# A change to a kernel

A Trainium2 kernel in raw Bass. Each change is traced through the code before it is run; then its result is given, and at the end why.

## The inputs

From the reference program:

~~~python
D_MODEL = 1024
BATCH = 1
SEQ = 128
DEPTH = 2
DEC_BATCH = 1
DEC_SEQ = 256
PAST_LEN = 128
GRID_W = 64
HEAD_DIM = 64
A_HEADS = 4
A_KV = 2
WINDOW = 128
B_HEADS = 4
B_KV = 2
Q_BLOCK = 128
ROPE_THETA = 10000.0
ROPE_QUARTER = HEAD_DIM // 4
SSM_HEADS = 8
SSM_HEAD_DIM = 64
D_SSM = SSM_HEADS * SSM_HEAD_DIM
SSM_GROUPS = 2
SSM_STATE = 64
CONV_W = 3
CHUNK = 128
XBC_DIM = D_SSM + 2 * SSM_GROUPS * SSM_STATE
D_MIX = A_HEADS * HEAD_DIM + B_HEADS * HEAD_DIM + D_SSM
IN_SIZES = (A_HEADS * HEAD_DIM, A_KV * HEAD_DIM, A_KV * HEAD_DIM,
            B_HEADS * HEAD_DIM, B_KV * HEAD_DIM, B_KV * HEAD_DIM,
            D_SSM, XBC_DIM, 2 * SSM_HEADS)
D_IN = (A_HEADS + 2 * A_KV + B_HEADS + 2 * B_KV) * HEAD_DIM + D_SSM + XBC_DIM + 2 * SSM_HEADS
N_EGROUPS = 4
EXPERTS_PER_GROUP = 4
N_EXPERTS = N_EGROUPS * EXPERTS_PER_GROUP
TOP_K_IN_GROUP = 2
D_EXPERT = 256
EPS = 1e-6
kernel_name = 'hymba_prefix_diffusion_step'
f32 = jnp.float32
~~~

The reference program's inputs, by name, type and shape:

~~~text
x_prompt: float32 [1, 128, 1024]
x_sample: float32 [1, 256, 1024]
cache_a_k: float32 [1, 2, 128, 2, 64]
cache_a_v: float32 [1, 2, 128, 2, 64]
cache_b_k: float32 [1, 2, 128, 2, 64]
cache_b_v: float32 [1, 2, 128, 2, 64]
state_ssm_fwd: float32 [1, 2, 8, 64, 64]
state_ssm_bwd: float32 [1, 2, 8, 64, 64]
c: float32 [1, 1024]
c_ctx: float32 [1024]
norm1_g: float32 [2, 1024]
norm2_g: float32 [2, 1024]
final_norm_g: float32 [1024]
w_ada: float32 [2, 1024, 6144]
b_ada: float32 [2, 6144]
w_in: float32 [2, 1024, 2320]
a_sink: float32 [2, 4]
q_norm_g: float32 [2, 64]
k_norm_g: float32 [2, 64]
conv_w: float32 [2, 3, 768]
conv_b: float32 [2, 768]
dt_bias: float32 [2, 2, 8]
a_log: float32 [2, 2, 8]
d_skip: float32 [2, 8]
ssm_norm_g: float32 [2, 512]
w_out: float32 [2, 1024, 1024]
w_router_group: float32 [2, 1024, 4]
b_router_group: float32 [2, 4]
w_router_expert: float32 [2, 1024, 16]
b_router_expert: float32 [2, 16]
w_gate: float32 [2, 16, 1024, 256]
w_up: float32 [2, 16, 1024, 256]
w_down: float32 [2, 16, 256, 1024]
~~~

## The kernel

This version passes the check below. Parts that the changes do not touch are left out, as marked.

~~~python
from contextlib import ExitStack
import numpy as np
import concourse.bass as bass
from concourse import mybir
from concourse.alu_op_type import AluOpType as ALU
ACT = mybir.ActivationFunctionType
F32 = mybir.dt.float32
F32R = mybir.dt.float32r
BF16 = mybir.dt.bfloat16
I32 = mybir.dt.int32
AX = mybir.AxisListType
P = 128
DEPTH, D, SEQ, DEC = 2, 1024, 128, 256
KD = D // P
TILES = (SEQ + DEC) // P
TOK = TILES * P
HD = 64
NH, NKV = 4, 2
SH, SG, DS = 8, 2, 512
XBC, DT = 768, 16
D_IN = 2320
OFF_B, OFF_Z, OFF_XBC, OFF_DT = 512, 1024, 1536, 2304
# ... lines 23 to 27 left out
PIECE = 2048
RING = 8
# ... lines 30 to 35 stand in the diff
T_DTB, T_AL, T_DSK, T_SINK, T_BG, T_BE, T_GQK = 0, 16, 32, 40, 44, 48, 64
N_TAB = T_GQK + 6 * HD
# ... lines 38 to 58 left out
    key = np.arange(DEC)[None, :]
# ... lines 60 to 81 left out
def parameters(i):
# ... lines 83 to 87 left out
    h0 = t[:, AT_H0:].reshape(P, DEPTH, 2, 2 * P)
    for l in range(DEPTH):
        for name, at in (("dt_bias", T_DTB), ("a_log", T_AL), ("d_skip", T_DSK), ("a_sink", T_SINK),
                         ("b_router_group", T_BG), ("b_router_expert", T_BE)):
# ... lines 92 to 106 left out
HEADS = [(m, t, kv, i) for m, t in BLOCKS for i in range(2) for kv in range(NKV)]
PAIRS = len(HEADS) // 2
# ... lines 109 to 130 left out
def moe_steps(p):
# ... lines 132 to 135 left out
    for e in range(NE + 1):
# ... lines 137 to 142 left out
        if e:
            s += [("down", p, e - 1)] + unit("down", e - 1)
    return s + [("scatter", p)]
def more_steps():
    return [s for p in range(1, TILES) for s in moe_steps(p)]
def layer_steps(l):
# ... lines 149 to 159 stand in the diff
    at = heads.index(("scores", 3))
    heads[at:at] = [("ssm_off", 2)]
    at = heads.index(("scores", 4))
    heads[at:at] = [("wsplit", 0)]
    at = heads.index(("scores", 2))
    heads[at:at] = [("turn_qk", 2)]
    rest = ada[6:8] + [("ada_turn", l, 1)] + ada[8:14]
# ... lines 167 to 178 left out
def build(nc, a, a_out):
    PASSES = TILES
    pieces = []
# ... lines 182 to 184 left out
    for l in range(DEPTH):
        first_late = None
        for s in STEPS[l]:
            if s == ("scores", 0):
                first_late = len(pieces)
            if s[0] == "xbc":
                if l == 0:
                    pieces.append(("first", 0, 0))
                for i in range(KD // 2):
# ... lines 194 to 200 stand in the diff
                pieces.append(("wout", l, s[1]))
            elif s[0] == "wout":
                pieces += [("wout", l, i) for i in (2, 3)]
            elif s[0] in ("gua", "gub", "down"):
                pieces.append((s[0], l, *s[1:]))
        late.update(pieces[first_late:])
# ... lines 207 to 214 stand in the diff
    loads = [0] * RING
    held = [{} for _ in range(DEPTH)]
    for n, key in enumerate(pieces):
        if key in late:
            layer = 0 if n < pieces.index(("xbc", 1, 0)) else 1
            if not held[layer]:
                held[layer] = {b: last_key[b] for b in range(HELD)}
            slots = range(HELD, RING)
            last_use[0:HELD] = [n + 0.1 * (b + 1) for b in range(HELD)]
# ... lines 224 to 230 stand in the diff
        for n, key in enumerate(more_pieces):
            key = (key[0], l, *key[1:])
            place[key], in_slot[key] = HELD + n % (RING - HELD), n // (RING - HELD) + 1
    with ExitStack() as ctx:
        def sb(name, shape, dt=F32, c=ctx):
            return c.enter_context(nc.sbuf_tensor(name, shape, dt))[:]
# ... lines 237 to 245 left out
            return more
        xT = sb("xT", [P, KD, TOK])
# ... lines 248 to 253 stand in the diff
        const = sb("const", [P, N_CONST])
        pcol = sb("pcol", [P, N_PCOL])
# ... lines 256 to 278 left out
        with mix:
            row = sb("row", [P, TILES, 1024], c=mix)
# ... lines 281 to 283 left out
            with ExitStack() as after_scan:
                o_lo = sb("o_lo", [P, 4, TOK], F32R, c=after_scan)
# ... lines 286 to 292 stand in the diff
            xs = sb("xs", [P, DS], c=mix)
            xdd = sb("xdd", [P, 2, SH, HD], c=mix)
            bro = sb("bro", [P, P], c=mix)
            dtx = sb("dtx", [P, 2, TILES, SH], c=mix)
            dtd = sb("dtd", [P, TILES, SH], c=mix)
            skip = sb("skip", [P, TILES, SH], c=mix)
# ... lines 299 to 320 left out
        with moe:
            splits.append(sb("split2", [P, 2, PIECE], F32R, c=moe))
            h_hi = sb("h_hi", [P, TILES, KD, P], F32R, c=moe)
# ... lines 324 to 342 left out
        ring_full = [sem(f"ring{b}_full") for b in range(RING)]
# ... lines 344 to 353 left out
        sig, per = {}, {}
        dve_steps, act_steps, pool_steps = counter(), counter(), counter()
# ... lines 356 to 362 stand in the diff
        more_full = [[sem(f"more{l}_bank{b}_full") for b in range(8)] for l in range(DEPTH)]
        more_read = [[sem(f"more{l}_bank{b}_read") for b in range(8)] for l in range(DEPTH)]
        more_ring = [{b: sem(f"more{l}_ring{b}_full") for b in range(HELD, RING)} for l in range(DEPTH)]
# ... lines 366 to 370 left out
        release, used_count = {}, counter()
# ... lines 372 to 380 left out
        def fill(key, b=None):
            if b is None:
                turn[0] = (turn[0] + 1) % 7
                b = turn[0]
            n_reads, n_fills = (more_reads[key[1]], more_fills[key[1]]) if more(key) else (reads, fills)
            before = n_reads[b]
            n_reads[b] += 1
            n_fills[b] += 1
            uses[key], read_at[key] = (b, n_fills[b]), n_reads[b]
            return read_sem(key), before
# ... lines 391 to 394 left out
        def bank(key):
            return psum[:, uses[key][0], :]
        def filled(key):
            return full_sem(key), 1
        def full(key):
            return full_sem(key), uses[key][1]
        def was_read(key):
            return read_sem(key), 1
        def taken(key):
            return read_sem(key), read_at[key]
        def landed(key):
            return (more_ring[key[1]] if more(key) else ring_full)[place[key]], 16 * in_slot[key]
        def slot(key):
            return ring[:, place[key], :]
        def modulated(l, n, c):
            at = 2 * l + n
            if at in (0, 2 * DEPTH):
                return sig["h"], (20 if at else 0) + c + 1
            return (sig["h_by_act"], 4 * (at - 1) + c // 2 + 1) if c % 2 else (sig["h"], KD + 4 * (at - 1) + c // 2 + 1)
        def used(key):
            release[key] = (pieces_used, used_count())
            return pieces_used, 1
        def unit_key(l, p, n):
            return (UNITS[n][0], l, p, UNITS[n][1])
        def spent(key):
            if more(key):
                done[key] = (more_units[key[1]], more_units_count[key[1]]())
# ... lines 422 to 427 stand in the diff
            key = ("xg", l, p, t, i)
            eng.wait_ge(*full(key))
            copy(xg[i][:, :, t, :], bank(key).rearrange("p (g s) -> p g s", g=NG)).then_inc(*was_read(key))
# ... lines 431 to 440 left out
        def _(pe):
            ident = c_("ident")
            def ada(l, t, k):
                key = ("ada", l, t)
                pe.wait_ge(*landed(("ada", l, t, k)))
                w = slot(("ada", l, t, k))
                if k == 0:
                    pe.wait_ge(*fill(key, 7))
# ... lines 449 to 452 left out
                if k == KD - 1:
                    last.then_inc(*filled(key))
                    used_with(("ada", l, t, k), key)
                else:
                    last.then_inc(*used(("ada", l, t, k)))
# ... lines 458 to 476 left out
            def first(j):
# ... lines 478 to 498 left out
            def moe(l, kind, arg):
# ... lines 500 to 539 left out
                elif kind in ("gua", "gub"):
# ... lines 541 to 550 left out
                    hi, lo = (splits[n % SPLITS][:, i, :].rearrange("p (t f) -> p t f", t=4) for i in range(2))
# ... lines 552 to 572 left out
                elif kind == "down":
# ... lines 574 to 578 left out
                    hi, lo = (splits[n % SPLITS][:, i, :].rearrange("p (f n) -> p f n", f=2) for i in range(2))
# ... lines 580 to 612 left out
            for l in range(DEPTH):
                for step in STEPS[l]:
# ... lines 615 to 623 left out
                    elif kind == "xbc":
                        pe.wait_ge(*fill(("dt", l)))
                        dtd = bank(("dt", l))
                        for i in range(KD // 2):
                            pe.wait_ge(*landed(("xbc", l, i)))
                            w = slot(("xbc", l, i))[:, 0:2 * (XBC + DT)].rearrange("p (k n) -> p k n", k=2)
                            for kk in range(2):
                                k = 2 * i + kk
                                pe.wait_ge(*modulated(l, 0, k))
# ... lines 633 to 636 left out
                                if k == KD - 1:
                                    last.then_inc(*filled(("dt", l)))
                                for c in range(6):
                                    if k == 0:
                                        pe.wait_ge(*fill(("xbc", l, c)))
# ... lines 642 to 647 left out
                                    if k == KD - 1:
                                        last.then_inc(*filled(("xbc", l, c)))
                            if i < KD // 2 - 1:
                                last.then_inc(*used(("xbc", l, i)))
                            else:
                                used_with(("xbc", l, i), ("xbc", l, 5))
# ... lines 654 to 685 stand in the diff
                        pe.wait_ge(*taken(("row", l, m, 0)))
                        pe.wait_ge(*taken(("row", l, m, 1)))
                        for t in range(2):
                            pe.wait_ge(*fill(("qkT", l, m, t)))
                            dst = bank(("qkT", l, m, t))
                            for i in range(3):
                                at = t * OFF_B + i * P
                                last = pe.transpose(dst[:, i * P:(i + 1) * P], row[:, m, at:at + P], ident)
                            last.then_inc(*filled(("qkT", l, m, t)))
                    elif kind == "ssm_in":
                        m = arg[0]
                        tok = slice(m * P, (m + 1) * P)
                        pe.wait_ge(sig["xbc_silu"], per["xbc_silu"] * l + 6)
                        pe.wait_ge(*fill(("xs", l, m)))
# ... lines 700 to 702 left out
                        last.then_inc(*filled(("xs", l, m)))
                        pe.wait_ge(*fill(("bg", l, m)))
                        dst = bank(("bg", l, m))
                        pe.transpose(dst[:, 0:P], xbc[:, 4, tok], ident)
                        for g in range(2):
                            if g:
                                pe.wait_ge(*fill(("bg1", l, m)))
# ... lines 710 to 712 left out
                            last.then_inc(*filled(("bg1" if g else "bg", l, m)))
                        if m == 0:
                            pe.wait_ge(sig["da"], per["da"] * l + 1)
                            pe.wait_ge(*fill(("cum", l)))
# ... lines 717 to 779 left out
                    elif kind == "scores":
# ... lines 781 to 790 left out
                        dsts = [bank(("scores", l, 2 * v + kv)) for kv in range(NKV)]
# ... lines 792 to 821 left out
                    elif kind == "values":
# ... lines 823 to 829 left out
                        for c in range(chunks):
                            for kv in range(NKV):
                                at = t * OFF_B + 384 + kv * HD
# ... lines 833 to 846 left out
                    elif kind == "wout":
                        for n, (half, part) in enumerate(OUT_UNITS):
                            pe.wait_ge(sig["mlo"], per["mlo"] * l + n + 1)
                            if half == 0:
# ... lines 851 to 853 left out
                                else:
                                    pe.wait_ge(sig["olo"], per["olo"] * l + 1)
                            hi, lo = out_parts(n)
                            a_hi, a_lo = (m_hi, m_lo) if part else (o_hi, o_lo)
                            for c in range(4 * half, 4 * half + 4):
                                cols = slice((c % 4) * P, (c % 4 + 1) * P)
                                if part:
                                    pe.wait_ge(*fill(("wout", l, c)))
# ... lines 862 to 867 left out
                                if not part:
                                    last.then_inc(*filled(("wout", l, c)))
                            if part:
                                last.then_inc(out_spent, 1)
                    elif kind == "router":
                        n = NG + NE
                        pe.wait_ge(par_in, 16)
                        pe.wait_ge(*fill(("logitsT", l)))
                        dst = bank(("logitsT", l))
                        for k in range(KD):
                            pe.wait_ge(*modulated(l, 1, k))
                            last = pe.matmul(dst[0:n, 0:TOK], wr[:, l, k, :], hT[:, k, :],
                                             start=(k == 0), stop=(k == KD - 1))
                        last.then_inc(*filled(("logitsT", l)))
                        pe.wait_ge(*taken(("logitsT", l)))
                        pe.wait_ge(*fill(("logits", l)))
                        dst = bank(("logits", l))
                        for m in range(TILES):
# ... lines 886 to 891 stand in the diff
                            pe.wait_ge(*fill(("hrow", l, m, half)))
# ... lines 893 to 896 left out
                            last.then_inc(*filled(("hrow", l, m, half)))
                    elif kind == "rank":
                        pe.wait_ge(sig["goh"], per["goh"] * l + 1)
                        pe.wait_ge(*fill(("rank", l)))
# ... lines 901 to 908 left out
                        last.then_inc(*filled(("rank", l)))
# ... lines 910 to 926 left out
        def _(sp):
# ... lines 928 to 930 left out
            def load(key):
                dst = slot(key)
                kind, l, at = key[0], key[1], key[2:]
                if kind == "first":
                    src = a["first"][at[0]]
                elif kind == "ada":
# ... lines 937 to 947 stand in the diff
                    src = a["w_down"][l, at[1]].rearrange("(f p) n -> p f n", p=P)
                    dst = dst.rearrange("p (f n) -> p f n", f=2)
                else:
                    src = a["w_gu"][l, at[1], 0 if kind == "gua" else 1]
                sp.dma_start(dst, src).then_inc(landed(key)[0], 16)
            until_experts = pieces[0:pieces.index(("gua", 0, 0, 0))]
            for n, key in enumerate(pieces):
                if n == 3:
                    sp.dma_start(const, a["const"]).then_inc(const_in, 16)
# ... lines 957 to 962 stand in the diff
                    sp.wait_ge(*done["down", 0, 0, NE - 1])
                load(key)
                l = key[1]
                if key != ("down", l, 0, NE - 1):
# ... lines 967 to 969 left out
                with sp.If(over != 0):
                    for former in pieces[n - (RING - HELD) + 1:n + 1]:
                        sp.wait_ge(*release[former])
                    for i, extra in enumerate(more_pieces):
                        extra = (extra[0], l, *extra[1:])
                        if i >= RING - HELD:
                            former = more_pieces[i - (RING - HELD)]
                            sp.wait_ge(*release[(former[0], l, *former[1:])])
                        load(extra)
                    sp.wait_ge(*done["down", l, PASSES - 1, NE - 1])
            for c in range(0, KD, 2):
                sp.wait_ge(*modulated(DEPTH, 0, c + 1))
                sp.dma_start(a_out[0][:, c:c + 2, :], hT[:, c:c + 2, :]).then_inc(y_out, 16)
# ... lines 983 to 986 left out
        def _(act):
# ... lines 988 to 991 left out
            def ada(l, t):
# ... lines 993 to 995 left out
                act.copy(ada_rows, src).then_inc(*was_read(key))
            def out_hi(l, n):
                act.wait_ge(*landed(("wout", l, n)))
                if n == 0:
                    for former in held[l].values():
                        act.wait_ge(*release[former])
# ... lines 1002 to 1004 left out
                    act.wait_ge(out_spent, 2 * l + 1)
# ... lines 1006 to 1011 stand in the diff
                        ins = act.activation(ud[:, 1, d, h, :], c_(tri), ACT.Copy,
# ... lines 1013 to 1025 left out
            def norm(l, n):
# ... lines 1027 to 1032 left out
                at = 2 * l + n
                if at in (0, 2 * DEPTH):
                    return
                for c in range(1, KD, 2):
                    if c < 4:
                        act.wait_ge(sig["hx"], 2 * at)
# ... lines 1039 to 1044 left out
            def moe(l, kind, arg):
# ... lines 1046 to 1082 left out
                elif kind == "turn_hid":
# ... lines 1084 to 1087 left out
                    act.copy(hidT[:, e % 2, :], src[:, 0:2 * P]).then_inc(raised("hthi", l, p), 1)
                elif kind == "down":
                    p, e = arg
                    if e % EPG == EPG - 1:
                        g = e // EPG
                        for half in range(2):
                            act.wait_ge(*full(("yg", l, p, g, half)))
                            src = bank(("yg", l, p, g, half))
                            act.copy(y_hi[:, g, half * 512:(half + 1) * 512], src).then_inc(raised("yhi", l, p), 1)
# ... lines 1097 to 1099 left out
            for l in range(DEPTH):
                for step in STEPS[l]:
                    kind, arg = step[0], step[1:]
                    if kind == "norm":
# ... lines 1104 to 1110 left out
                        if not (l or arg[0]):
                            for j in range(KD):
                                key = ("first", 0, j)
                                act.wait_ge(*full(key))
# ... lines 1115 to 1120 stand in the diff
                            act.activation(a_exp, tab[:, :, T_AL:T_AL + DT], ACT.Exp).then_inc(setup_act, 1)
# ... lines 1122 to 1147 stand in the diff
                        act.activation(nrm[:, 8:14], nrm[:, 0:6], ACT.Ln, bias=eps_col, scale=1.0 / HD).then_inc(act_step, 1)
                        act.wait_ge(act_step, act_steps())
                        act.activation(nrm[:, 16:22], nrm[:, 8:14], ACT.Exp, scale=-0.5).then_inc(sig["brs"], 1)
                        if m == 0:
                            act.wait_ge(sig["prep"], per["prep"] * l + 1)
# ... lines 1153 to 1155 left out
                    elif kind == "turn_qk":
                        m = arg[0]
                        for t in range(2):
# ... lines 1159 to 1161 left out
                            act.copy(qkT[:, 3 * t:3 * t + 3, m * P:(m + 1) * P], src).then_inc(*was_read(key))
                    elif kind == "ssm_in":
# ... lines 1164 to 1170 left out
                        act.copy(xs, src).then_inc(*was_read(key))
                        if m:
                            act.wait_ge(*taken(("seg", l, m - 1, 1)))
                        else:
# ... lines 1175 to 1177 left out
                            act.activation(ex.rearrange("p k d m h -> p (k d m h)"), src, ACT.Exp).then_inc(*was_read(key))
# ... lines 1179 to 1290 left out
        def _(dve):
# ... lines 1292 to 1304 left out
            def ada(l, t):
# ... lines 1306 to 1329 left out
            def first(j):
# ... lines 1331 to 1340 left out
            def norm(l, n):
# ... lines 1342 to 1350 left out
                for c0, c1 in ((0, 1), (1, 4), (4, KD)) if l or n else ((0, 1), (1, KD)):
                    src = bank(key)[:, 0:TOK].unsqueeze(1).to_broadcast((P, c1 - c0, TOK))
                    ins = tt(hT[:, c0:c1, :], xT[:, c0:c1, :], src, ALU.mult)
                    if c1 == KD:
                        ins.then_inc(*was_read(key))
                        dve.wait_ge(*taken(key))
                    elif l or n:
                        ins.then_inc(sig["hx"], 1)
                        dve.wait_ge(sig["hx"], 2 * (2 * l + n - 1) + (1 if c0 == 0 else 2))
# ... lines 1360 to 1362 left out
                    for c in range(c0, c1):
# ... lines 1364 to 1367 left out
                        for j, part in ((0, slice(0, P)), (1, slice(P, TOK))):
                            ins = ts(hT[:, c, part], hT[:, c, part], amul[:, l, n, c, j:j + 1],
                                     mods[:, l, (SH1, SH2)[n] + c, j:j + 1], ALU.mult, ALU.add)
                        ins.then_inc(sig["h"], 1)
            def out_lo(l, n):
# ... lines 1373 to 1378 stand in the diff
                for j, part in ((0, slice(0, P)), (1, slice(P, TOK))):
                    ins = stt(xT[:, c, part], src[:, part], mods[:, l, gate + c, j:j + 1], xT[:, c, part],
                              ALU.mult, ALU.add)
                ins.then_inc(*was_read(key))
# ... lines 1383 to 1411 left out
            def moe(l, kind, arg):
# ... lines 1413 to 1436 left out
                elif kind == "split":
                    p, n = arg
                    dve.wait_ge(raised("whi", l, p), times("whi", l, p, n + 1))
                    hi, lo = splits[n % SPLITS][:, 0, :], splits[n % SPLITS][:, 1, :]
                    tt(lo, slot(unit_key(l, p, n)), hi.bitcast(F32), ALU.subtract).then_inc(raised("wlo", l, p), 1)
                elif kind == "turn_hid":
# ... lines 1443 to 1445 left out
                    tt(hidT_lo[:, e % 2, :], bank(key)[:, 0:2 * P], hidT[:, e % 2, :].bitcast(F32), ALU.subtract)\
                        .then_inc(*was_read(key))
                elif kind == "down":
                    p, e = arg
                    if e % EPG == EPG - 1:
                        g = e // EPG
                        for half in range(2):
                            key = ("yg", l, p, g, half)
                            part = slice(half * 512, (half + 1) * 512)
                            dve.wait_ge(raised("yhi", l, p), times("yhi", l, p, 2 * g + half + 1))
                            tt(y_lo[:, g, part], psum[:, uses[key][0], :],
                                             y_hi[:, g, part].bitcast(F32), ALU.subtract).then_inc(*was_read(key))
# ... lines 1458 to 1460 left out
            for l in range(DEPTH):
                for step in STEPS[l]:
                    kind, arg = step[0], step[1:]
                    if kind == "flag":
                        continue
                    if kind == "norm":
# ... lines 1467 to 1472 stand in the diff
                            dve.tensor_copy(ident_b, c_("ident"))
                            dve.tensor_copy(sides[:, 0, :], c_("after"))
                            dve.tensor_copy(sides[:, 1, :], c_("before"))
# ... lines 1476 to 1484 left out
                        tt(dtw[:, 0, :].rearrange("p (m n) -> p m n", n=DT),
                                         src[:, 0:TILES * DT].rearrange("p (m n) -> p m n", n=DT), bias, ALU.add).then_inc(*was_read(key))
                        dve.wait_ge(*taken(key))
                        stt(dtw[:, 1, :], dtw[:, 0, :], -1.0, dtw[:, 0, :], ALU.mult, ALU.min).then_inc(sig["dt_na"], 1)
                        for c in range(6):
# ... lines 1490 to 1494 left out
                            ts(xbc[:, c, :], src[:, 0:TOK], cw[1], cb, ALU.mult, ALU.add).then_inc(dve_step, 1)
                            dve.wait_ge(dve_step, dve_steps())
                            for b0, b1 in ((0, P), (P, TOK)):
                                ins = stt(xbc[:, c, b0 + 1:b1], src[:, b0:b1 - 1], cw[0], xbc[:, c, b0 + 1:b1],
                                          ALU.mult, ALU.add)
                            ins.then_inc(dve_step, 1)
                            dve.wait_ge(dve_step, dve_steps())
# ... lines 1502 to 1507 stand in the diff
                        dve.wait_ge(dve_step, dve_steps())
                        tt(dtw[:, 3, :], dtw[:, 1, :], dtw[:, 3, :], ALU.subtract)
# ... lines 1510 to 1520 left out
                        stt(dav, dts, -1.0, a_exp[:, l, :].unsqueeze(1).to_broadcast((P, TILES, DT)),
                                         ALU.mult, ALU.mult).then_inc(sig["da"], 1)
                        dve.wait_ge(sig["da"], per["da"] * l + 1)
                        dve.tensor_copy(da_hi, dav).then_inc(dve_step, 1)
# ... lines 1525 to 1530 stand in the diff
                        dve.wait_ge(*taken(("row", l, m, 1)))
                        b6 = row[:, m, OFF_B:OFF_B + 6 * HD]
# ... lines 1533 to 1548 left out
                        ins.then_inc(sig["prep"], 1)
                    elif kind == "ssm_in":
# ... lines 1551 to 1570 left out
                        for g in range(2):
                            key = ("bg1" if g else "bg", l, m)
                            src = both[g]
                            part = cbw[:, 4 * g:4 * g + 4, :]
# ... lines 1575 to 1585 left out
                    elif kind == "ssm_y":
# ... lines 1587 to 1592 left out
                        if m:
# ... lines 1594 to 1596 left out
                            for g in range(2):
                                part = slice(64 * g, 64 * g + 64)
# ... lines 1599 to 1755 left out
                    elif kind == "h_lo":
                        for m in range(TILES):
                            for half in range(2):
# ... lines 1759 to 1762 left out
                                part = slice(64 * half, 64 * half + 64)
# ... lines 1764 to 1800 left out
        def _(pool):
# ... lines 1802 to 1804 left out
            for l in range(DEPTH):
                for step in STEPS[l]:
# ... lines 1807 to 1810 left out
                    if m:
                        pool.wait_ge(*full(("seg", l, m - 1, 1)))
# ... lines 1813 to 1823 left out
                    pool.wait_ge(sig["skip"], per["skip"] * l + m + 1)
                    xh = xs.rearrange("p (h n) -> p h n", h=SH)
                    tt(yx.rearrange("p (h n) -> p h n", h=SH), xh,
                                    skip[:, m, :].unsqueeze(2).to_broadcast((P, SH, HD)), ALU.mult).then_inc(sig["yx"], 1)
                    if m:
                        pool.wait_ge(*full(("state", l, m - 1)))
# ... lines 1830 to 1836 stand in the diff
    from concourse.bass_utils import run_bass_kernel_spmd as run
    nc = bacc.Bacc("TRN2", target_bir_lowering=False, num_devices=1)
    host = {n: np.asarray(v) for n, v in inputs.items()}
    arrays = {n: np.ascontiguousarray(host[n]) for n in _WEIGHTS}
    arrays["const"] = constants()
    arrays["w_gu"] = np.ascontiguousarray(np.stack([host[n].reshape(DEPTH, NE, P, 2, 4, FE) for n in ("w_gate", "w_up")], 5)
                                          .transpose(0, 1, 3, 2, 4, 5, 6).reshape(DEPTH, NE, 2, P, PIECE))
    arrays["pcol"] = columns(host)
# ... lines 1845 to 1850 stand in the diff
    w[:, 0:4 * P] = w[:, 0:4 * P].reshape(DEPTH, 2, NKV, 2, HD, D).transpose(0, 1, 3, 2, 4, 5).reshape(DEPTH, 4 * P, D)
    arrays["w_out"] = np.ascontiguousarray(w.reshape(DEPTH, 2, 4, P, 2, 512).transpose(0, 4, 1, 3, 2, 5)
                                           .reshape(DEPTH, 2, 2, P, PIECE))
    a = {n: nc.dram_tensor("in_" + n, v.shape, F32, kind="ExternalInput").ap() for n, v in arrays.items()}
# ... lines 1855 to 1860 left out
~~~

## The check

Each version is built for the chip and then run in the instruction-level simulator with its race detector on. The run must end, and the outputs must be finite and agree with the reference within bounds. A version can fail by a data race, a semaphore race, a deadlock, NaN or inf, wrong values, a read of memory that it has not written, or a refusal by the build. The simulator fills memory that was never written with NaN and refuses most reads of bytes that still belong to an earlier tile.

## Change 1, to the kernel above

~~~diff
--- before.py
+++ after.py
@@ -30,6 +30,8 @@
 HELD = 3
 SPLITS = 3
 WINDOW = 128
+PARTS = 6
+H_AT = 6
 SH1, SC1, G1, SH2, SC2, G2 = (8 * i for i in range(6))
 R_N1, R_N2, R_BADA, R_CW, R_CB, R_SG = 0, 8, 16, 64, 82, 88
 N_PROW = 92
@@ -149,11 +151,14 @@
     ada = [("ada", l, t, k) for t in (1, 2) for k in range(KD)]
     ahead = [("ada", l + 1, 0, k) for k in range(KD)] if l + 1 < DEPTH else []
     early = 3 if l else 0
-    s = [("norm", 0)] + ada[:early] + [("xbc",)]
-    s += [("rows", 0, 0), ("rows", 0, 1), ("ssm_in", 0), ("rows", 0, 2), ("seg", 0), ("prep", 0), ("rows", 1, 0),
-          ("ssm_y", 0), ("ssm_in", 1), ("seg", 1), ("turn_qk", 0), ("rows", 1, 1), ("rows", 1, 2), ("prep", 1),
-          ("ssm_y", 1), ("ssm_in", 2), ("seg", 2), ("turn_qk", 1), ("rows_last",), ("prep", 2),
-          ("ssm_y", 2), ("silu_z",)] + ada[early:6]
+    s = [("norm", 0)] + ada[:early] + [("w_split", 0), ("h_split", 0), ("w_split", 1), ("h_split", 1), ("w_split", 2), ("xbc",)]
+    s += [("rows", p, m) for p in (0, 1) for m in range(TILES)]
+    def rows(g, m):
+        return [("rows", 2 * g, m), ("rows", 2 * g + 1, m)]
+    s += [("rest",), ("ssm_in", 0)] + rows(1, 0) + [("seg", 0), ("prep", 0), ("w_split", 4)] + rows(1, 1)
+    s += [("ssm_y", 0), ("ssm_in", 1), ("seg", 1), ("prep", 1)] + rows(1, 2) + [("w_split", 5), ("turn_qk", 0)]
+    s += [("ssm_y", 1), ("ssm_in", 2)] + rows(2, 0) + [("seg", 2), ("turn_qk", 1), ("prep", 2)] + rows(2, 1) + rows(2, 2)
+    s += [("ssm_y", 2), ("silu_z",)] + ada[early:6]
     heads = head_steps()
     at = heads.index(("scores", 2))
     heads[at:at] = [("ssm_off", 1)]
@@ -194,7 +199,8 @@
                     pieces.append(("xbc", l, i))
                     if l == 0:
                         pieces += [("first", 0, j) for j in (2 * i + 1, 2 * i + 2) if j < KD]
-                pieces += [("win", l, k) for k in range(KD)]
+                pieces += [("win", l, p) for p in range(5)] + [("w_hi", l, 2), ("win", l, 5), ("w_hi", l, 4), ("h_hi", l, 0),
+                                                               ("h_hi", l, 1), ("w_hi", l, 5)]
             elif s[0] == "ada":
                 pieces.append(s)
             elif s[0] == "wsplit":
@@ -207,8 +213,13 @@
     for s in more_steps():
         if s[0] in ("gua", "gub", "down"):
             more_pieces.append(s)
-    def in_experts(key):
-        return key[0] in ("gua", "gub", "down")
+    held_by = {}
+    for l in range(DEPTH):
+        held_by.update({("win", l, 4): ("xbc", l, 3), ("win", l, 5): ("win", l, 0), ("w_hi", l, 2): ("xbc", l, 2),
+                        ("w_hi", l, 4): ("win", l, 1), ("w_hi", l, 5): ("xbc", l, 2),
+                        ("h_hi", l, 0): ("xbc", l, 0), ("h_hi", l, 1): ("xbc", l, 1)})
+    def made_here(key):
+        return key[0] in ("w_hi", "h_hi")
     place, in_slot, former_in = {}, {}, {}
     last_use = list(range(-RING, 0))
     last_key = [None] * RING
@@ -224,7 +235,11 @@
         else:
             slots = range(RING)
         b = min(slots, key=lambda x: last_use[x])
-        loads[b] += 1
+        if key in held_by:
+            b = place[held_by[key]]
+        elif key[0] == "xbc" and key[2] < 2:
+            b = H_AT + key[2]
+        loads[b] += not made_here(key)
         place[key], in_slot[key], former_in[key] = b, loads[b], last_key[b]
         last_use[b], last_key[b] = n, key
     for l in range(DEPTH):
@@ -248,6 +263,12 @@
         with ExitStack() as shared:
             hT = sb("hT", [P, KD, TOK], c=shared)
             ring = sb("ring", [P, RING, PIECE], c=shared)
+        with ExitStack() as shared:
+            hT_lo = sb("hT_lo", [P, KD, TOK], F32R, c=shared)
+            ring_r = sb("ring_r", [P, RING, PIECE], F32R, c=shared)
+        with ExitStack() as shared:
+            sb("ring_front", [P, KD * TOK + H_AT * PIECE], c=shared)
+            hT_hi = sb("hT_hi", [P, KD, TOK], F32R, c=shared)
         splits = [sb(f"split{b}", [P, 2, PIECE], F32R) for b in range(2)]
         hidT_lo = sb("hidT_lo", [P, 2, FE], F32R)
         sb("ring_rest", [P, KD * TOK + RING * PIECE - 4 * PIECE - 2 * FE])
@@ -286,7 +307,11 @@
             xbc = sb("xbc", [P, 6, TOK], c=mix)
             with ExitStack() as after_scores:
                 o_hi = sb("o_hi", [P, 4, TOK], F32R, c=after_scores)
+            with ExitStack() as ahead_of_qk:
+                w_hi0 = sb("w_hi0", [P, PIECE], F32R, c=ahead_of_qk)
             qkT = sb("qkT", [P, 6, TOK], c=mix)
+            with ExitStack() as ahead_of_state:
+                w_hi1 = sb("w_hi1", [P, PIECE], F32R, c=ahead_of_state)
             y = sb("y", [P, TILES, DS], c=mix)
             with ExitStack() as after_state:
                 m_lo = sb("m_lo", [P, 4, TOK], F32R, c=after_state)
@@ -356,7 +381,7 @@
         for name, n in (
                 ("sq", 2 * KD), ("fold", 2), ("rstd", 2), ("h", 20), ("h_by_act", 12), ("hx", 6), ("xbc_silu", 6), ("dt_na", 1), ("dt_u", 1),
                 ("dt_r", 1), ("da", 1), ("bss", 3), ("brs", 3), ("prep", 3), ("ud", 3), ("ud_lo", 3), ("da_lo", 1), ("xd", 3), ("yx", 3),
-                ("mhi", 4), ("mlo", 4), ("mixhi", 4), ("ohi", 1), ("olo", 1), ("wb", 3), ("dtd", 1), ("skip", 3), ("seg", 6), ("zs", 1), ("nb", PAIRS), ("es", PAIRS // 2), ("pn", PAIRS), ("yz", 1), ("yrs", 1), ("yn", 1),
+                ("mhi", 4), ("mlo", 4), ("mixhi", 4), ("ohi", 1), ("olo", 1), ("wb", 3), ("dtd", 1), ("skip", 3), ("seg", 6), ("in_hi", PARTS + 2), ("in_lo", PARTS + 3), ("zs", 1), ("nb", PAIRS), ("es", PAIRS // 2), ("pn", PAIRS), ("yz", 1), ("yrs", 1), ("yn", 1),
                 ("flag", 1), ("ge0", 1), ("ge", 1), ("ed0", 1), ("ed", 1), ("goh", 1), ("cw", 1), ("hhi", 6),
                 ("sel", 1), ("sgl", NE), ("yhi", 2 * NG), ("whi", 3 * NE), ("wlo", 3 * NE), ("hthi", NE)):
             sig[name], per[name] = sem(name), n
@@ -422,6 +447,17 @@
             else:
                 done[key] = (units_spent, units_count())
             return done[key][0], 1
+        IN_HI = {name: n + 1 for n, name in enumerate(("w0", "h0", "w1", "h1", "w2", "w3", "w4", "w5"))}
+        IN_LO = {name: n + 1 for n, name in enumerate(("w0", "h0", "w1", "h1", "w2", "h2", "w3", "w4", "w5"))}
+        def in_hi(l, name):
+            return sig["in_hi"], per["in_hi"] * l + IN_HI[name]
+        def in_lo(l, name):
+            return sig["in_lo"], per["in_lo"] * l + IN_LO[name]
+        def win_hi(l, p):
+            slots = {2: ("w_hi", l, 2), 4: ("w_hi", l, 4), 5: ("w_hi", l, 5)}
+            return ring_r[:, place[slots[p]], :] if p in slots else w_hi1 if p == 1 else w_hi0
+        def win_lo(l, p):
+            return ring_r[:, place["win", l, p], :]
         def used_with(key, filling):
             release[key] = full(filling)
         def gathered(eng, copy, l, p, t, i):
@@ -654,32 +690,36 @@
                         if l == 0:
                             pe.wait_ge(const_in, 16)
                     elif kind == "rows":
-                        m, g = arg
-                        pe.wait_ge(*fill(("row", l, m, g)))
-                        dst = bank(("row", l, m, g))
-                        for k in range(KD):
-                            pe.wait_ge(*landed(("win", l, k)))
-                            w = slot(("win", l, k))
-                            last = pe.matmul(dst[:, 0:512], hT[:, k, m * P:(m + 1) * P],
-                                             w[:, g * 512:(g + 1) * 512], start=(k == 0), stop=(k == KD - 1))
-                        last.then_inc(*filled(("row", l, m, g)))
-                    elif kind == "rows_last":
-                        m = TILES - 1
-                        for g in range(3):
-                            pe.wait_ge(*fill(("row", l, m, g)))
-                        dsts = [bank(("row", l, m, g)) for g in range(3)]
-                        for k in range(KD):
-                            pe.wait_ge(*landed(("win", l, k)))
-                            w = slot(("win", l, k))
-                            for g in range(3):
-                                last = pe.matmul(dsts[g][:, 0:512], hT[:, k, m * P:(m + 1) * P],
-                                                 w[:, g * 512:(g + 1) * 512], start=(k == 0), stop=(k == KD - 1))
-                                if k == KD - 1:
-                                    last.then_inc(*filled(("row", l, m, g)))
-                            if k < KD - 1:
-                                last.then_inc(*used(("win", l, k)))
-                            else:
-                                used_with(("win", l, k), ("row", l, m, 2))
+                        p, m = arg
+                        g, half = divmod(p, 2)
+                        key = ("row", l, m, g)
+                        pe.wait_ge(*in_lo(l, f"w{p}"))
+                        if p < 2:
+                            pe.wait_ge(*in_lo(l, f"h{2 * p}"))
+                        if not half:
+                            pe.wait_ge(*fill(key))
+                        dst = bank(key)
+                        hi, lo = (w.rearrange("p (k n) -> p k n", k=4) for w in (win_hi(l, p), win_lo(l, p)))
+                        tok = slice(m * P, (m + 1) * P)
+                        for j in range(4):
+                            k = 4 * half + j
+                            for i, (x, w) in enumerate(((hT_hi, hi), (hT_hi, lo), (hT_lo, hi))):
+                                last = pe.matmul(dst, x[:, k, tok], w[:, j, :], start=(k == 0 and i == 0),
+                                                 stop=(k == KD - 1 and i == 2))
+                        if half:
+                            last.then_inc(*filled(key))
+                        if m == TILES - 1:
+                            if p == 0:
+                                last.then_inc(*used(("win", l, 0)))
+                            elif p == 1:
+                                used_with(("win", l, 1), key)
+                            elif p == 3:
+                                for spent_here in (("win", l, 2), ("win", l, 3), ("w_hi", l, 2)):
+                                    used_with(spent_here, key)
+                            elif p == 5:
+                                for spent_here in (("win", l, 4), ("win", l, 5), ("w_hi", l, 4), ("w_hi", l, 5),
+                                                   ("h_hi", l, 0), ("h_hi", l, 1)):
+                                    used_with(spent_here, key)
                     elif kind == "turn_qk":
                         m = arg[0]
                         pe.wait_ge(sig["prep"], per["prep"] * l + m + 1)
@@ -886,6 +926,8 @@
                             last = pe.transpose(dst[:, m * n:(m + 1) * n], lgT[:, m * P:(m + 1) * P],
                                                 ident[0:n, 0:n])
                         last.then_inc(*filled(("logits", l)))
+                    elif kind in ("w_split", "h_split", "rest"):
+                        continue
                     elif kind == "hrow":
                         m = arg[0]
                         for half in range(2):
@@ -937,11 +979,9 @@
                     t, k = at
                     src = a["w_ada"][l, k * P:(k + 1) * P, t * PIECE:(t + 1) * PIECE]
                 elif kind == "xbc":
-                    src = a["w_in"][l, 2 * at[0] * P:2 * (at[0] + 1) * P, OFF_XBC:D_IN].rearrange(
-                        "(k p) n -> p k n", p=P)
-                    dst = dst[:, 0:2 * (XBC + DT)].rearrange("p (k n) -> p k n", k=2)
+                    src, dst = a["w_xbc"][l, at[0]], dst[:, 0:2 * (XBC + DT)]
                 elif kind == "win":
-                    src, dst = a["w_in"][l, at[0] * P:(at[0] + 1) * P, 0:OFF_XBC], dst[:, 0:OFF_XBC]
+                    src = a["w_rows"][l, at[0]]
                 elif kind == "wout":
                     src = a["w_out"][l, OUT_UNITS[at[0]][0], OUT_UNITS[at[0]][1]]
                 elif kind == "down":
@@ -957,6 +997,8 @@
                 if n == RING + KD // 2:
                     sp.dma_start(par, a["par"]).then_inc(par_in, 16)
                 former = former_in[key]
+                if made_here(key):
+                    continue
                 if former:
                     sp.wait_ge(*release[former])
                 if place[key] < HELD and key not in until_experts:
@@ -1006,6 +1048,13 @@
                 else:
                     act.wait_ge(*full(("wout", l, 3)))
                 act.copy(splits[out_split(n)][:, 0, :], slot(("wout", l, n))).then_inc(sig["mhi"], 1)
+            def split_win(l, p):
+                act.wait_ge(*landed(("win", l, p)))
+                if p in (2, 4, 5):
+                    act.wait_ge(*release[former_in["w_hi", l, p]])
+                elif p == 3:
+                    act.wait_ge(*release["win", l, 0])
+                act.copy(win_hi(l, p), slot(("win", l, p))).then_inc(sig["in_hi"], 1)
             def masked_rest(m):
                 for d, tri in enumerate(("incl_f", "incl_b")):
                     for h in range(SH):
@@ -1115,6 +1164,16 @@
                                 act.copy(ada_rows[:, 0:2 * P], bank(key)[:, 0:2 * P]).then_inc(*was_read(key))
                     elif kind == "ada" and arg[2] == KD - 1:
                         ada(arg[0], arg[1])
+                    elif kind == "w_split":
+                        split_win(l, arg[0])
+                    elif kind == "h_split":
+                        part = slice(4 * arg[0], 4 * arg[0] + 4)
+                        for c in (part.stop - 2, part.stop - 1):
+                            act.wait_ge(*modulated(l, 0, c))
+                        if arg[0] == 0:
+                            for i in range(2):
+                                act.wait_ge(*release["xbc", l, i])
+                        act.copy(hT_hi[:, part, :], hT[:, part, :]).then_inc(sig["in_hi"], 1)
                     elif kind == "xbc":
                         if l == 0:
                             act.wait_ge(par_in, 16)
@@ -1122,26 +1181,31 @@
                         for c in range(6):
                             act.wait_ge(*taken(("xbc", l, c)))
                             act.activation(xbc[:, c, :], xbc[:, c, :], ACT.Silu).then_inc(sig["xbc_silu"], 1)
+                            if c == 3:
+                                split_win(l, 3)
                         act.preload_act_table_set("natural_log_exp_and_others")
                         act.wait_ge(sig["dt_na"], per["dt_na"] * l + 1)
                         ins = act.activation(dtw[:, 1, :], dtw[:, 1, :], ACT.Exp)
                         ins.then_inc(sig["dt_u"], 1)
                         act.wait_ge(sig["dt_u"], per["dt_u"] * l + 1)
                         act.activation(dtw[:, 2, :], dtw[:, 1, :], ACT.Ln, bias=one_col).then_inc(sig["dt_r"], 1)
+                    elif kind == "rest":
                         act.wait_ge(sig["da_lo"], per["da_lo"] * l + 1)
                         masked_rest(0)
-                    elif kind in ("rows", "rows_last"):
-                        m = arg[0] if arg else TILES - 1
-                        for g in range(3) if kind == "rows_last" else arg[1:]:
-                            key = ("row", l, m, g)
-                            act.wait_ge(*full(key))
-                            src = bank(key)
-                            if g == 2:
-                                act.copy(z[:, m, :], src).then_inc(*was_read(key))
-                                continue
-                            act.copy(row[:, m, g * 512:g * 512 + 256].rearrange("p (b a d) -> p a b d", a=2, b=2),
-                                     src[:, 0:256].rearrange("p (a b d) -> p a b d", a=2, b=2))
-                            act.copy(row[:, m, g * 512 + 256:(g + 1) * 512], src[:, 256:512]).then_inc(*was_read(key))
+                    elif kind == "rows":
+                        p, m = arg
+                        if p % 2 == 0:
+                            continue
+                        g = p // 2
+                        key = ("row", l, m, g)
+                        act.wait_ge(*full(key))
+                        src = bank(key)
+                        if g == 2:
+                            act.copy(z[:, m, :], src).then_inc(*was_read(key))
+                            continue
+                        act.copy(row[:, m, g * 512:g * 512 + 256].rearrange("p (b a d) -> p a b d", a=2, b=2),
+                                 src[:, 0:256].rearrange("p (a b d) -> p a b d", a=2, b=2))
+                        act.copy(row[:, m, g * 512 + 256:(g + 1) * 512], src[:, 256:512]).then_inc(*was_read(key))
                     elif kind == "prep":
                         m = arg[0]
                         act.wait_ge(sig["bss"], per["bss"] * l + m + 1)
@@ -1373,6 +1437,12 @@
                 dve.wait_ge(sig["mhi"], per["mhi"] * l + n + 1)
                 hi, lo = splits[out_split(n)][:, 0, :], splits[out_split(n)][:, 1, :]
                 tt(lo, slot(("wout", l, n)), hi.bitcast(F32), ALU.subtract).then_inc(sig["mlo"], 1)
+            def split_win(l, p):
+                dve.wait_ge(*in_hi(l, f"w{p}"))
+                tt(win_lo(l, p), slot(("win", l, p)), win_hi(l, p).bitcast(F32), ALU.subtract).then_inc(sig["in_lo"], 1)
+            def split_h(l, i, c0, c1):
+                dve.wait_ge(*in_hi(l, f"h{i}"))
+                tt(hT_lo[:, c0:c1, :], hT[:, c0:c1, :], hT_hi[:, c0:c1, :].bitcast(F32), ALU.subtract).then_inc(sig["in_lo"], 1)
             def residual(key, c, l, gate):
                 dve.wait_ge(*full(key))
                 src = bank(key)
@@ -1467,6 +1537,11 @@
                         norm(l, arg[0])
                     elif kind == "ada_turn":
                         ada(*arg)
+                    elif kind == "w_split":
+                        split_win(l, arg[0])
+                    elif kind == "h_split":
+                        dve.wait_ge(*release["xbc", l, 1 + arg[0]])
+                        split_h(l, arg[0], 4 * arg[0], 4 + 2 * arg[0])
                     elif kind == "xbc":
                         if l == 0:
                             dve.wait_ge(const_in, 16)
@@ -1502,6 +1577,9 @@
                             stt(xbc[:, c, 0:P - 1], src[:, 1:P], cw[2], xbc[:, c, 0:P - 1], ALU.mult, ALU.add)
                             stt(xbc[:, c, P:TOK - 1], src[:, P + 1:TOK], cw[2], xbc[:, c, P:TOK - 1],
                                               ALU.mult, ALU.add).then_inc(*was_read(key))
+                            if c == 2:
+                                dve.wait_ge(*release["xbc", l, KD // 2 - 1])
+                                split_h(l, 1, KD - 2, KD)
                         dve.wait_ge(sig["dt_u"], per["dt_u"] * l + 1)
                         ts(dtw[:, 3, :], dtw[:, 1, :], 1.0, -1.0, ALU.add, ALU.add)
                         ts(dtw[:, 4, :], dtw[:, 1, :], 1.0, None, ALU.add).then_inc(dve_step, 1)
@@ -1525,6 +1603,7 @@
                         dve.wait_ge(dve_step, dve_steps())
                         tt(da_lo, dav, da_hi.bitcast(F32), ALU.subtract).then_inc(sig["da_lo"], 1)
                         tt(dtd, dts[:, :, 0:SH], dts[:, :, SH:2 * SH], ALU.subtract).then_inc(sig["dtd"], 1)
+                        split_win(l, 3)
                     elif kind == "prep":
                         m = arg[0]
                         dve.wait_ge(*taken(("row", l, m, 0)))
@@ -1830,7 +1909,7 @@
                     for d in range(2):
                         ins = tt(xdd[:, d, :, :], xh, dtx[:, d, m, :].unsqueeze(2).to_broadcast((P, SH, HD)), ALU.mult)
                     ins.then_inc(sig["xd"], 1)
-_WEIGHTS = ["w_ada", "w_in", "w_out", "w_down"]
+_WEIGHTS = ["w_ada", "w_out", "w_down"]
 _OUTS = [(P, KD, TOK)] + [(1, DEPTH, SEQ, NKV, HD)] * 4 + [(1, DEPTH, SH, HD, 64)] * 2
 def kernel(**inputs):
     import concourse.bacc as bacc
@@ -1845,6 +1924,11 @@
     arrays["first"] = np.ascontiguousarray(host["w_ada"][0, :, 0:2 * D].reshape(KD, P, 2, KD, P).transpose(3, 1, 0, 2, 4)
                                            .reshape(KD, P, PIECE))
     arrays["par"] = parameters(host)
+    w = host["w_in"]
+    arrays["w_xbc"] = np.ascontiguousarray(w[:, :, OFF_XBC:].reshape(DEPTH, KD // 2, 2, P, XBC + DT).transpose(0, 1, 3, 2, 4)
+                                           .reshape(DEPTH, KD // 2, P, 2 * (XBC + DT)))
+    arrays["w_rows"] = np.ascontiguousarray(w[:, :, 0:OFF_XBC].reshape(DEPTH, 2, 4, P, 3, 512).transpose(0, 4, 1, 3, 2, 5)
+                                            .reshape(DEPTH, PARTS, P, PIECE))
     x = np.concatenate([host["x_prompt"][0], host["x_sample"][0]], 0)
     arrays["xT"] = np.ascontiguousarray(x.T.reshape(KD, P, TOK).transpose(1, 0, 2))
     w = arrays["w_out"].copy()
~~~

### Trace

1. The hunks in order.
 - Constants: `PARTS = 6`, `H_AT = 6`.
 - `layer_steps`: new steps `w_split`, `h_split`, `rest`; `rows` now carries (part, tile).
 - Pieces: six `win` parts plus `w_hi` and `h_hi` markers that reserve slots without a load.
 - Placement: `held_by`; `xbc` 0 and 1 forced to slots 6 and 7; `loads` not raised for markers.
 - SBUF: aliases `hT_lo`, `ring_r`, `hT_hi`, `w_hi0`, `w_hi1`.
 - Semaphores `in_hi` (8 per layer) and `in_lo` (9 per layer), with helpers.
 - PE: `rows` becomes three F32R products per chunk into the row bank. `rows_last` goes. New kinds are skipped.
 - SP: sources `w_xbc` and `w_rows`; markers skipped after `former`.
 - ACT: `split_win`, `h_split`, `rest`; `rows` evacuates on odd parts.
 - DVE: `split_win`, `split_h`.
 - Host: packs `w_xbc` and `w_rows`.

2. Semaphore counts. ACT raises `in_hi` in the order w0, h0, w1, h1, w2, then w3 in the Silu loop, then w4 and w5: 8 = PARTS + 2. DVE raises w0, h0, w1, h1 (chunks 4-5), w2, h2 (chunks 6-7, after c == 2), w3, w4, w5: 9 = PARTS + 3. Both agree with `IN_HI` and `IN_LO`. PE at p = 1 waits `h2`, which follows h1 in that order. This closes.

3. Aliases. `hT` takes 8*384 = 3072 words and each slot 2048. `ring_front` is 3072 + 6*2048 words, so `hT_hi` starts at slot 6. Chunks 0 to 4 use words 0-1919 of slot 6. Chunk 5 uses words 1920-2047 of slot 6 and 0-255 of slot 7. Chunks 6 and 7 end at word 1023 of slot 7. So slots 6 and 7 must be free of live parts while `hT_hi` lives.

4. In-place low halves. DVE overwrites chunks 0-3 of `hT` after `release["xbc", l, 1]`, chunks 4-5 after `release["xbc", l, 2]`, and 6-7 after release 3. PE reads chunks 2i and 2i+1 in piece i, so every PE read of the fp32 values is over. The ACT copy precedes through `in_hi`. This closes.

5. Are slots 6 and 7 really free? The placement loop is printed whole, so layer 0 can be run by hand. `last_use` starts at -8..-1. Nothing printed places a piece before `first` 0. The `par` load at n == 12 fits the 8 `first` plus 4 `xbc` that precede the `win` parts.
 - n0 first0 -> 0; n1 xbc0 -> 6 (forced); n2 first1 -> 1; n3 first2 -> 2; n4 xbc1 -> 7 (forced); n5 first3 -> 3; n6 first4 -> 4; n7 xbc2 -> 5.
 - n8: `last_use` is [0,2,3,5,6,7,1,4], so first5 -> 0. n9: slot 6 holds 1, the least, so first6 -> 6. n10: xbc3 -> 1. n11: first7 -> 2.
 - n12: `last_use` is [8,10,11,5,6,7,9,4]. The least is slot 7, so win0 -> 7.
 - n13 win1 -> 3; n14 win2 -> 4; n15: slot 5 holds 7, the least, so win3 -> 5. n16 win4 -> slot of xbc3 = 1. n17 w_hi2 -> slot of xbc2 = 5, former win3. n18 win5 -> slot of win0 = 7.
 The forced `H_AT` branch fixes only where `xbc` goes. Nothing keeps a later `min(slots, ...)` from choosing 6, 7 or 5.

6. Does first6 in slot 6 collide with `h_split` 0? ACT's `for j in range(KD)` waits `full(("first", 0, j))` for all eight before the split steps in ACT's sequence, if that loop belongs to the norm step as its `not (l or arg[0])` test suggests. PE has then read first6. This would close on that wait.

7. Does win0 in slot 7 collide with `h_split` 1?
 - SP loads win0 after `release` of xbc1. ACT's `split_win(l, 0)` copies it to `w_hi0` and raises w0.
 - DVE waits `in_hi(l, "w0")`, then runs `tt(win_lo(l, p), slot(("win", l, p)), ...)`, reading and writing all 2048 words of slot 7. PE later reads `win_lo(l, 0)` there for p = 0.
 - ACT goes on: `h_split` 0 (chunks 0-3, slot 6 only), `w_split` 1, then `h_split` 1, which writes `hT_hi[:, 4:8, :]`, words 0-1023 of slot 7 included.
 - ACT's waits between w0 and that write are `modulated` 2, 3, 6, 7, `release` of xbc 0 and 1, and `landed` win1. The modulation increments come from DVE's norm or ACT itself and precede DVE's `split_win` 0. The releases come from PE's xbc matmuls, and `landed` win1 from a DMA that follows its former's release. None follows DVE's subtraction.
 - In the other direction, DVE's subtraction waits only for w0, raised before the ACT write.
 The DVE write and the ACT write on words 0-1023 of slot 7 are therefore unordered. The Trainium skill's architecture page says the engines run in parallel and synchronize only through semaphores. This one does not close.

8. Does w_hi2 in slot 5 close? ACT `split_win(0, 2)` waits `release[former_in["w_hi", 0, 2]]`, and that former is win3. PE sets it with `used_with` to the filling of `("row", l, 2, 1)` at p == 3, m == 2. That group starts at p = 2, which waits `in_lo(l, "w2")`, and that needs DVE after ACT's own w2. The loop is ACT -> PE -> DVE -> ACT. ACT sits before `xbc`, so it never reaches the Silu loop either. The hang is certain if the run gets that far. It comes after `h_split` 1 in ACT's sequence.

9. The remaining places, briefly.
 - `w_hi0` is reused at p == 3 after `release["win", l, 0]`, the last p = 0 matmul: ordered.
 - `qkT` covers `w_hi0` (2304 words against 2048) and is first written at `turn_qk` 0, after PE's part-3 matmuls that end group 1 on tile 2: ordered through `prep` and `fill`.
 - F32R operands are written by ACT and DVE as F32R tiles, and each matmul writes 512 fp32 columns, one bank.
 - The host reshape of `w_rows` gives (layer, group, half, partition, 4*512) = [2, 6, 128, 2048], which matches `divmod(p, 2)` and `rearrange("p (k n)", k=4)`.
 - Layer 1 depends on left-out steps and is not needed.

10. Weighing. Two faults share one cause: the least-recently-used choice puts win0 into slot 7 and win3 into slot 5, both reserved by position for split data. The ACT write of the upper `hT_hi` chunks against the DVE in-place split of win0 is met first, since it stands one step before the ACT wait that closes the cycle. An address-based race detector should stop there on any schedule. If it did not, the run would hang at `w_split` 2. The forecast is a data race, with the deadlock as the second candidate.

Verdict before the run: it fails with a data race (chance of passing: 6 in 100).

### Result

The version failed with a data race.

~~~text
RaceCondition: Single-core race (core 0)
WRITE(hT_hi) without proper synchronization with prior op WRITE(ring_r) which is DVE instruction #47, but this WRITE is only synchronized with DVE instructions through #46.
Prior Instruction I-11667 : DVE TensorTensor wait:S[in_hi]>=1 out=[dt.float32r@ring_r_set+14336:[[16384, 128], [1, 2048]]] in=[dt.float32@ring_set+14336:[[16384, 128], [1, 2048]], dt.float32@w_hi0_set:[[2048, 128], [1, 2048]]] op=AluOpType.subtract  update:S[in_lo]++1
Current Instruction I-8984 : ACT TensorCopy wait:S[h]>=8 out=[dt.float32r@hT_hi_set+1536:[[3072, 128], [1, 1536]]] in=[dt.float32@hT_set+1536:[[3072, 128], [1, 1536]]]  update:S[in_hi]++1
~~~

## Trying a fix

Step 7 found it: `ring_r_set+14336` is slot 7, where DVE #47 splits `win` 0, and ACT's `hT_hi_set+1536` write covers its words 0-1023. Steps 5 and 8 name the rest: `win` 0 to 3 need the four slots that no `xbc` piece of their layer holds.

~~~diff
--- before.py
+++ after.py
@@ -240,4 +240,7 @@
         elif key[0] == "xbc" and key[2] < 2:
             b = H_AT + key[2]
+        elif key[0] == "win":
+            reserved = [place["xbc", key[1], i] for i in range(KD // 2)]
+            b = min((x for x in slots if x not in reserved), key=lambda x: last_use[x])
         loads[b] += not made_here(key)
         place[key], in_slot[key], former_in[key] = b, loads[b], last_key[b]
~~~

Layer 0 now places `win` 0 to 3 in slots 3, 4, 0 and 2, so slots 6 and 7 stay clear for `hT_hi`, and the former of `w_hi` 2 is `xbc` 2, which ends the wait cycle of step 8. Their formers are `first` pieces, likely released early. Four slots serve four parts in either layer, and no space or semaphore is added. Layer 1's rotation and left-out steps could still hide a second fault, yet passing is more likely. Chance of passing: 77 in 100.

The patched version passed the check.

The run confirms the placement as a whole: with the new `win` branch, neither the race nor a hang appears. It does not test the race and the wait cycle apart, and the patched version was not run on a chip. The patch cures the fault and gives up no part of the change. `("first", 0, 6)` still takes slot 6, so `h_split` 0 leans on ACT's wait for all eight `first` pieces, whose norm step is partly left out.

## Why change 1 failed

The rule that decides the case comes from the Trainium skill's architecture page: engines synchronize only through semaphores, and unsynced concurrent access to the same memory is a real hazard. Before the change, in the printed lines, only loads wrote slots 6 and 7, each behind `sp.wait_ge(*release[former])` where the slot had a former piece.

A chip would be harmed: the run would hang at `w_split` 2 by the wait cycle of step 8 (not run).

The trace in hindsight. Steps 5 and 7 decided it, and both hold. Step 6 rested on an assumption, marked as such, about the left-out lines between `if kind == "norm":` and the loop. The patched version still places `first` 6 there and passes, which agrees with that assumption without isolating it. Step 8's second fault recounts correctly, but no run showed the hang itself. The patched version lacks it in layer 0: `w_hi` 2 still goes to slot 5, but its former is now `xbc` 2, which PE releases in its `xbc` step without needing ACT's copy into `w_hi` 2. Step 9 reaches the right end for `qkT` but names the wrong waits: `prep` of tile 0 and the bank's `fill` do not follow the part-3 matmuls on tile 2. PE's program order puts those matmuls before the `turn_qk` 0 transposes, and ACT's copy must follow the transposes; its wait for them is in left-out lines.

To carry over. When a tensor is aliased over fixed ring slots while a least-recently-used rule places pieces, run the placement by hand. For each piece that lands in those slots, or in a slot reserved for a later marker, check that its last use is ordered before the write of the alias, by a wait that does not itself need that write.
